# Two layers combining a bidirectional state-space scan with differential attention

A Trainium2 kernel in Tile, and a series of changes to it. Each change is traced through the code, then its result is given.

The kernel normalises 256 tokens of width 2048 and runs two layers, each with an input projection, a state-space branch, a four-pair differential attention branch, gating, an output projection and a layer norm. Weights stream through "raw" buffers, are split into high and low float32r halves, and each product is three matmuls accumulated in PSUM. Python generators called lanes trace the state-space and attention work between projection steps: every `step` ends in `side`, which advances lanes that are ready within a cost budget. All SBUF tiles come from one pool with tagged slots, so layer-norm inputs and scan states share "H", and seven kinds of 8 KiB tile and the 7 KiB W share three "a8" slots. Tile orders engines and DMAs from the traced reads and writes, and a slot passes on only when every accessor of its tile is done.

## The inputs

The reference program's inputs, by name, type and shape:

~~~text
x: float32 [1, 256, 2048]
ln_emb_g: float32 [2048]
ln_emb_b: float32 [2048]
w_in: float32 [2, 2048, 6144]
ssm_lam_re: float32 [2, 2, 64, 64]
ssm_lam_im: float32 [2, 2, 64, 64]
ssm_log_step: float32 [2, 2, 64]
ssm_b_re: float32 [2, 2, 64, 64, 16]
ssm_b_im: float32 [2, 2, 64, 64, 16]
ssm_c_re: float32 [2, 2, 64, 16, 64]
ssm_c_im: float32 [2, 2, 64, 16, 64]
ssm_d: float32 [2, 1024]
w_glu: float32 [2, 1024, 1024]
b_glu: float32 [2, 1024]
lambda_q1: float32 [2, 64]
lambda_k1: float32 [2, 64]
lambda_q2: float32 [2, 64]
lambda_k2: float32 [2, 64]
attn_norm_g: float32 [2, 128]
w_out: float32 [2, 2048, 2048]
ln_g: float32 [2, 2048]
ln_b: float32 [2, 2048]
~~~

## The kernel

This version passes the check below.

~~~python
import math
from contextlib import ExitStack
import concourse.bass as bass
import concourse.tile as tile
from concourse import mybir
from concourse._compat import with_exitstack
F32 = mybir.dt.float32
F32R = mybir.dt.float32r
AF = mybir.ActivationFunctionType
ALU = mybir.AluOpType
AX = mybir.AxisListType
D = 2048
S = 256
DEPTH = 2
G = 64
NK = 64
NH = 8
KT = 4
EPS = 1e-5
ALPHA = (2.0 * DEPTH) ** 0.25
TWO_PI = 2.0 * math.pi
MAGIC = 12582912.0
CW1 = 6.28125
CW2 = 1.9350051879882812e-3
CW3 = 3.0199159819567529e-7
C_ID, C_SEL, C_EYE, C_MF, C_MB, C_COS, C_SIN, C_HP, C_W = 0, 128, 192, 208, 209, 210, 466, 722, 723
RAW_BUFS = 4
SPLIT_AHEAD = 2
BUDGET = 1.45
@with_exitstack
def kernel_body(
    ctx: ExitStack,
    tc: tile.TileContext,
    x: bass.AP,
    ln_emb_g: bass.AP,
    ln_emb_b: bass.AP,
    w_in: bass.AP,
    ssm_lam_re: bass.AP,
    ssm_lam_im: bass.AP,
    ssm_log_step: bass.AP,
    ssm_b_re: bass.AP,
    ssm_b_im: bass.AP,
    ssm_c_re: bass.AP,
    ssm_c_im: bass.AP,
    ssm_d: bass.AP,
    w_glu: bass.AP,
    b_glu: bass.AP,
    lambda_q1: bass.AP,
    lambda_k1: bass.AP,
    lambda_q2: bass.AP,
    lambda_k2: bass.AP,
    attn_norm_g: bass.AP,
    w_out: bass.AP,
    ln_g: bass.AP,
    ln_b: bass.AP,
    consts: bass.AP,
    out: bass.AP,
):
    nc = tc.nc
    V, A, PE, GP, SY = nc.vector, nc.scalar, nc.tensor, nc.gpsimd, nc.sync
    mult, add, sub = ALU.mult, ALU.add, ALU.subtract
    sb = ctx.enter_context(tc.tile_pool(name="sb", bufs=1))
    pp = ctx.enter_context(tc.tile_pool(name="pp", bufs=1, space=bass.MemoryType.PSUM))
    def T(shape, tag, bufs=1, dt=F32):
        return sb.tile(shape, dt, tag=tag, name=tag, bufs=bufs)
    def PS(shape, tag, bufs):
        return pp.tile(shape, F32, tag=tag, name=tag, bufs=bufs)
    def tp_bank(shape):
        return PS(shape, "tp", 2)
    def ss_bank(shape):
        return PS(shape, "ss", 2)
    cst = T([128, C_W], "cst")
    SY.dma_start(cst, consts)
    ident = cst[:, C_ID:C_ID + 128]
    sel = cst[:, C_SEL:C_SEL + 64]
    eye = cst[:, C_EYE:C_EYE + 16]
    maskf = cst[:, C_MF:C_MF + 1]
    maskb = cst[:, C_MB:C_MB + 1]
    cos = cst[:, C_COS:C_COS + 256]
    sin = cst[:, C_SIN:C_SIN + 256]
    halfpi = cst[:, C_HP:C_HP + 1]
    mhalf = T([128, 2], "mhalf")
    GP.memset(mhalf, -0.5)
    xv = x[0].rearrange("(k j) d -> j k d", j=4)
    ov = out[0].rearrange("(k j) d -> j k d", j=4)
    xres = tc.dram_tile([S, D], F32, name="xres")
    rpart = tc.dram_tile([S, D], F32, name="rpart")
    u_dr = tc.dram_tile([1024, S], F32, name="u_dr")
    y_dr = tc.dram_tile([1024, S], F32, name="y_dr")
    tab_dr = tc.dram_tile([128, 5, 256], F32, name="tab_dr")
    tabs = {}
    jobs = []
    for l in range(DEPTH):
        for s in range(4):
            jobs += [(l, "in", 0, s), (l, "in", 1, s)]
        order = [2, 3]
        for hp in range(4):
            order += [8 + hp, 12 + hp, 16 + hp]
        order += list(range(20, 24)) + list(range(4, 8))
        for cb in order:
            jobs += [(l, "in", cb, s) for s in range(4)]
        for cb in range(8):
            jobs += [(l, "out", cb, 2), (l, "out", cb, 3)]
        for cb in range(4):
            jobs += [(l, "glu", cb, 0), (l, "glu", cb, 1)]
        for cb in range(8):
            jobs += [(l, "out", cb, 0), (l, "out", cb, 1)]
    raws, split = {}, {}
    def load(i):
        if i >= len(jobs):
            return
        l, kind, cb, s = jobs[i]
        src = {"in": w_in, "glu": w_glu, "out": w_out}[kind][l]
        raw = T([128, KT, 256], "raw", RAW_BUFS)
        SY.dma_start(
            raw,
            src[s * KT * 128:(s + 1) * KT * 128, cb * 256:(cb + 1) * 256].rearrange("(k p) c -> p k c", p=128),
        )
        raws[i] = raw
    def do_split(i):
        if i >= len(jobs):
            return
        raw = raws.pop(i)
        wh = T([128, KT, 256], "wh", SPLIT_AHEAD + 1, F32R)
        wl = T([128, KT, 256], "wl", SPLIT_AHEAD + 1, F32R)
        A.copy(wh, raw)
        V.tensor_tensor(wl, raw, wh.bitcast(F32), sub)
        split[i] = (wh, wl)
    def mm3(o, lh, ll, rh, rl, first, last):
        PE.matmul(o, lhsT=lh, rhs=rh, start=first, stop=False, skip_group_check=True)
        PE.matmul(o, lhsT=lh, rhs=rl, start=False, stop=False, skip_group_check=True)
        PE.matmul(o, lhsT=ll, rhs=rh, start=False, stop=last, skip_group_check=True)
    class Pair:
        def __init__(self):
            self.h = [T([128, 8, 256], f"xh{i}", 1, F32R) for i in range(1)]
            self.l = [T([128, 8, 256], f"xl{i}", 1, F32R) for i in range(1)]
        def more(self):
            self.h.append(T([128, 8, 256], "xh1", 1, F32R))
            self.l.append(T([128, 8, 256], "xl1", 1, F32R))
        def hi(self, kt):
            return self.h[kt // 8][:, kt % 8]
        def lo(self, kt):
            return self.l[kt // 8][:, kt % 8]
    def ln_tiles():
        h = T([128, 16 * 65 * 8], "H")
        r = h[:, 0:4096].rearrange("p (i d) -> p i d", i=2)
        return r, h[:, 4096:6144], h[:, 6144:8192]
    def load_gb(gt, bt, gsrc, bsrc):
        SY.dma_start(gt, gsrc.unsqueeze(0).to_broadcast([128, D]))
        SY.dma_start(bt, bsrc.unsqueeze(0).to_broadcast([128, D]))
    def ln_stats(r, i, c, st):
        V.bn_stats(st[:, i, c, :], r[:, i, c * 512:(c + 1) * 512])
    def ln_finish(r, gt, bt, st, dst):
        ms, rs = [], []
        for i in range(2):
            mv = T([128, 2], "mv", 2)
            V.bn_aggr(mv, st[:, i].rearrange("p c s -> p (c s)"))
            rstd = T([128, 1], "rstd", 2)
            GP.tensor_scalar(rstd, mv[:, 1:2], EPS, None, add)
            GP.tensor_tensor(rstd, rstd, mhalf[:, 0:1], ALU.pow)
            ms.append(mv)
            rs.append(rstd)
        X = None
        if dst is None:
            X = Pair()
            X.more()
        for c in range(4):
            cs = slice(c * 512, (c + 1) * 512)
            for i in range(2):
                V.scalar_tensor_tensor(r[:, i, cs], r[:, i, cs], ms[i][:, 0:1], gt[:, cs], sub, mult)
                V.scalar_tensor_tensor(r[:, i, cs], r[:, i, cs], rs[i], bt[:, cs], mult, add)
            if dst is None:
                SY.dma_start(xres[:, cs].rearrange("(i p) d -> p i d", p=128), r[:, :, cs])
                for k2 in range(2):
                    t = tp_bank([128, 2, 256])
                    for k in range(2):
                        kt = c * 4 + k2 * 2 + k
                        for i in range(2):
                            PE.transpose(t[:, k, i * 128:(i + 1) * 128], r[:, i, kt * 128:(kt + 1) * 128], ident)
                    kt = c * 4 + k2 * 2
                    h, lo_ = X.h[kt // 8][:, kt % 8:kt % 8 + 2], X.l[kt // 8][:, kt % 8:kt % 8 + 2]
                    A.copy(h, t)
                    V.tensor_tensor(lo_, t, h.bitcast(F32), sub)
            else:
                for j in range(4):
                    SY.dma_start(dst[j][:, cs], r[64 * (j % 2):64 * (j % 2) + 64, j // 2, cs])
        return X
    def ssm_tables():
        W = T([128, 14, 128], "a8", 3)
        tab = T([128, 16, 128], "a8", 3)
        lr, li, zr, zi, n, t0, sn, cn, ar, ai, nr, cr, ci, t1 = [W[:, i, :] for i in range(14)]
        ls = T([128, 2], "p_ls")
        for l in range(2):
            ps = slice(64 * l, 64 * l + 64)
            SY.dma_start(lr[ps].rearrange("g (d p) -> g d p", d=2), ssm_lam_re[l].rearrange("d g p -> g d p"))
            SY.dma_start(li[ps].rearrange("g (d p) -> g d p", d=2), ssm_lam_im[l].rearrange("d g p -> g d p"))
            for d in range(2):
                SY.dma_start(ls[ps, d:d + 1], ssm_log_step[l, d].unsqueeze(1))
        step = T([128, 2], "p_st")
        A.activation(step, ls, AF.Exp)
        for d in range(2):
            dsl = slice(64 * d, 64 * d + 64)
            V.tensor_scalar(zr[:, dsl], lr[:, dsl], step[:, d:d + 1], None, mult)
            V.tensor_scalar(zi[:, dsl], li[:, dsl], step[:, d:d + 1], None, mult)
        mag = t1
        A.activation(mag, zr, AF.Exp)
        V.tensor_scalar(n, zi, 1.0 / TWO_PI, MAGIC, mult, add)
        V.tensor_scalar(n, n, MAGIC, None, sub)
        for cw in (CW1, CW2, CW3):
            V.scalar_tensor_tensor(zi, n, -cw, zi, mult, add)
        V.tensor_scalar(zi, zi, 3.1415925, -3.1415925, ALU.min, ALU.max)
        A.activation(sn, zi, AF.Sin)
        A.activation(t0, zi, AF.Abs)
        A.activation(cn, t0, AF.Sin, bias=halfpi, scale=-1.0)
        V.tensor_tensor(ar, mag, cn, mult)
        V.tensor_tensor(ai, mag, sn, mult)
        V.tensor_scalar(nr, ar, 1.0, None, sub)
        den = zr
        V.tensor_tensor(den, lr, lr, mult)
        V.tensor_tensor(t0, li, li, mult)
        V.tensor_tensor(den, den, t0, add)
        V.tensor_tensor(cr, nr, lr, mult)
        V.tensor_tensor(t0, ai, li, mult)
        V.tensor_tensor(cr, cr, t0, add)
        V.tensor_tensor(ci, ai, lr, mult)
        V.tensor_tensor(t0, nr, li, mult)
        V.tensor_tensor(ci, ci, t0, sub)
        V.reciprocal(den, den)
        V.tensor_tensor(tab[:, 0, :], cr, den, mult)
        V.tensor_tensor(tab[:, 4, :], ci, den, mult)
        def cmul(dr, di, pr, pi, qr, qi):
            V.tensor_tensor(dr, pr, qr, mult)
            V.tensor_tensor(t0, pi, qi, mult)
            V.tensor_tensor(dr, dr, t0, sub)
            V.tensor_tensor(di, pr, qi, mult)
            V.tensor_tensor(t0, pi, qr, mult)
            V.tensor_tensor(di, di, t0, add)
        for m in range(1, 4):
            cmul(tab[:, m, :], tab[:, 4 + m, :], tab[:, m - 1, :], tab[:, 3 + m, :], ar, ai)
        V.tensor_copy(tab[:, 8, :], ar)
        V.tensor_copy(tab[:, 12, :], ai)
        for m in range(1, 4):
            cmul(tab[:, 8 + m, :], tab[:, 12 + m, :], tab[:, 7 + m, :], tab[:, 11 + m, :], ar, ai)
        for l in range(2):
            tt = T([128, 5, 256], "tab" if l == 0 else "kx")
            tv = tt[:, 0:4, :].rearrange("p t (g j) -> p t g j", j=4)
            lv = tt[:, 4, :].rearrange("p (v o r g) -> p v o r g", v=2, o=16, r=2)
            ls_ = slice(64 * l, 64 * l + 64)
            for q in range(4):
                t = tp_bank([128, 4, 64])
                for j in range(4):
                    PE.transpose(t[:, j, :], tab[ls_, 4 * q + j, :], ident[ls_, ls_])
                for half in range(2):
                    hs = slice(64 * half, 64 * half + 64)
                    src = t[hs].rearrange("p j g -> p g j")
                    if (half == 0) == (q < 2):
                        src = src[:, :, ::-1]
                    A.copy(tv[hs, q], src)
                if q >= 2:
                    src = t[:, 3, :].rearrange("p (o g) -> p o g", g=4)
                    A.copy(lv[:, q - 2, :, 0, :], src)
                    A.mul(lv[:, q - 2, :, 1, :], src, 1.0 if q == 2 else -1.0)
            if l == 0:
                tabs[0] = tt
            else:
                SY.dma_start(tab_dr, tt)
    cz = [T([128, 2, 8, 32], f"cz{i}") for i in range(2)]
    lt = [T([128, 8, 4, 16], f"lt{i}") for i in range(1)]
    for t in cz + lt:
        GP.memset(t, 0.0)
    class Ssm:
        pass
    ssm = {}
    def ssm_load(l):
        z = ssm[l] = Ssm()
        z.ublocks = 0
        if l == 0:
            z.tab = tabs[0]
        else:
            z.tab = T([128, 5, 256], "tab")
            SY.dma_start(z.tab, tab_dr)
        nat = T([128, 2, 1024], "a8", 3)
        for ri, src in enumerate((ssm_b_re, ssm_b_im)):
            SY.dma_start(nat[64 * ri:64 * ri + 64], src[l].rearrange("d g p c -> g d (p c)"))
        cn = T([128, 2, 8, 128], "a8", 3)
        for ri, src in enumerate((ssm_c_re, ssm_c_im)):
            for d in range(2):
                SY.dma_start(
                    cn[:, ri, :, 64 * d:64 * d + 64],
                    src[l, d].rearrange("(o g) c p -> (g c) o p", o=8),
                )
        z.dd = T([128, 16], "dd")
        GP.memset(z.dd, 0.0)
        for gi in range(4):
            SY.dma_start(
                z.dd[32 * gi:32 * gi + 16, :],
                ssm_d[l].rearrange("(q g c) -> g c q", g=4, c=16)[gi],
            )
        yield 0.0, 2
        z.B = T([128, 2, 64, 16], "bh")
        z.C = T([128, 2, 64, 16], "c8")
        natv = nat.rearrange("q d (p c) -> q (d p) c", c=16)
        Bv = z.B.rearrange("p r g c -> p (r g) c")
        for q in range(4):
            t = tp_bank([128, 4, 128])
            for c in range(4):
                PE.transpose(t[:, c, :], natv[:, :, 4 * q + c], ident)
            A.copy(Bv[:, :, 4 * q:4 * q + 4], t.rearrange("p c g -> p g c"))
            yield 0.0, 1
        Cv = z.C.rearrange("p r (o g) c -> p r o (g c)", o=8)
        for ri in range(2):
            for q in range(2):
                t = tp_bank([128, 4, 128])
                for o in range(4):
                    PE.transpose(t[:, o, :], cn[:, ri, 4 * q + o, :], ident)
                A.mul(Cv[:, ri, 4 * q:4 * q + 4, :], t, 1.0 if ri == 0 else -1.0)
                yield 0.0, 1
    def part(w, z, o, tr, M, m0, m1, op, r):
        gs = slice(8 * o, 8 * o + 8)
        x2 = T([128, 8, 4, 16], "x2")
        for dst, a, m in ((x2, tr + 1, m1), (w[:, r], tr, m0)):
            t = z.tab[:, a, 32 * o:32 * o + 32].rearrange("p (g j) -> p g j", j=4)
            V.tensor_tensor(dst, t.unsqueeze(3).to_broadcast([128, 8, 4, 16]),
                            M[:, m, gs, :].unsqueeze(2).to_broadcast([128, 8, 4, 16]), mult)
        V.tensor_tensor(w[:, r], w[:, r], x2, op)
    def ssm_in(l):
        z = ssm[l]
        z.H = T([128, 16 * 65 * 8], "H").rearrange("p (q k r g) -> p q k r g", q=16, r=2, g=4)
        z.kx = T([128, 16, 7, 16], "kx")
        z.U = T([128, 32, 64], "a8", 3)
        ws = {}
        def wt(o, ri):
            return z.H[:, 2 * o + ri, 0:64].rearrange("p k r g -> p (k r g)").rearrange("p (a b) -> p a b", a=4)
        def trans(o, ri):
            t = tp_bank([128, 4, 128])
            for pr in range(4):
                PE.transpose(t[:, pr, :], ws[o][:, ri, 2 * pr:2 * pr + 2].rearrange("p g j c -> p (g j c)"), ident)
            A.copy(wt(o, ri), t)
        def kernels(o):
            w, c_ = ws[o], cz[o % 2]
            k_ps = tp_bank([128, 2, 64])
            for g in range(8):
                for ri in range(2):
                    gi = g % 4
                    PE.matmul(k_ps[32 * gi:32 * gi + 32, g // 4, :], lhsT=c_[:, ri, g, :],
                              rhs=w[:, ri, g].rearrange("p j c -> p (j c)"),
                              start=ri == 0, stop=ri == 1, tile_position=(0, 32 * gi))
            kx = z.kx[:, 2 * o:2 * o + 2].rearrange("p q m c -> p q (m c)")
            A.activation(kx[:, :, 0:64], k_ps, AF.Copy, scale=maskf)
            A.activation(kx[:, :, 64:112], k_ps[:, :, 16:64], AF.Copy, scale=maskb)
            V.scalar_tensor_tensor(kx[:, :, 48:64], k_ps[:, :, 0:16], maskb, kx[:, :, 48:64], mult, add)
        def states(o):
            ps = []
            for g2 in range(2):
                rows = slice(64 * g2, 64 * g2 + 64)
                s_ = ss_bank([128, 2, 4, 64])
                ps.append(s_)
                for ri in range(2):
                    w = wt(o, ri)
                    for pr in range(4):
                        u = z.U[rows, 4 * o + pr, :]
                        for d in range(2):
                            ds = slice(64 * d, 64 * d + 64)
                            PE.matmul(s_[ds, ri, pr, :], lhsT=w[rows, pr, ds],
                                      rhs=u if d == 0 else u[:, ::-1], start=True, stop=True)
            for g2 in range(2):
                for q in range(2):
                    A.copy(z.H[:, 2 * o + q, 1:65, :, g2::2].rearrange("p k r g -> p r g k"),
                           ps[g2][:, :, 2 * q:2 * q + 2, :])
        done = 0
        for o in range(10):
            if o < 8:
                w = ws[o] = T([128, 2, 8, 4, 16], "w4", 2)
                part(w, z, o, 0, z.B, 0, 1, sub, 0)
                gs = slice(8 * o, 8 * o + 8)
                GP.tensor_copy(cz[o % 2][0:64, :, :, 0:16], z.C[0:64, :, gs, :])
                GP.tensor_copy(cz[o % 2][64:128, :, :, 16:32], z.C[64:128, :, gs, :])
            if 0 < o <= 8:
                trans(o - 1, 1)
                kernels(o - 1)
            yield 1.8, 1
            if o < 8:
                part(ws[o], z, o, 0, z.B, 1, 0, add, 1)
                trans(o, 0)
            while done < o and done < 2 * z.ublocks:
                states(done)
                done += 1
                yield 1.8 if done == 1 else 0.3, 1
            if o == 8:
                kd = z.kx[:, :, 3, :]
                t = T([128, 16, 16], "x2")
                V.tensor_tensor(t, eye.unsqueeze(1).to_broadcast([128, 16, 16]),
                                z.dd.unsqueeze(2).to_broadcast([128, 16, 16]), mult)
                V.tensor_tensor(kd, kd, t, add)
            yield 1.8, 1
        while done < 8:
            if done < 2 * z.ublocks:
                states(done)
                done += 1
            yield 0.1, 1
        GP.memset(z.H[:, :, 0], 0.0)
    def ssm_scan(l):
        z = ssm[l]
        lam = z.tab[:, 4, :].rearrange("p (v q e) -> p v q e", v=2, q=16)
        for s in range(1, 64):
            h = z.H[:, :, s].rearrange("p q r g -> p q (r g)")
            nx = z.H[:, :, s + 1]
            a = T([128, 2, 16, 2, 4], "sa", 2)
            V.tensor_tensor(a.rearrange("p v q r g -> p v q (r g)"), lam,
                            h.unsqueeze(1).to_broadcast([128, 2, 16, 8]), mult)
            V.tensor_tensor(a[:, 0], a[:, 0], nx, add)
            V.tensor_tensor(nx, a[:, 0], a[:, 1, :, ::-1, :], add)
            yield 0.72, 0
    def ssm_out(l):
        z = ssm[l]
        y4s = {}
        hcs = T([128, 2, 2, 2, 4, 64], "bh")
        z.yT = z.yh = None
        selv = sel.rearrange("p (a b c) -> p a b c", a=2, b=2)
        ws = {}
        lps = {}
        def toep(o):
            lp = tp_bank([128, 2, 4, 2, 16])
            for q in range(2):
                kx = z.kx[:, 2 * o + q].rearrange("p m c -> p (m c)")
                for j in range(4):
                    for g2 in range(2):
                        PE.matmul(lp[64 * g2:64 * g2 + 64, q, j], lhsT=kx[:, 16 * (3 - j):16 * (3 - j) + 64],
                                  rhs=selv[:, :, g2, :], start=True, stop=True)
            for q in range(2):
                for g2 in range(2):
                    rows = slice(64 * g2, 64 * g2 + 64)
                    A.copy(lt[0][rows, 4 * q + g2:4 * q + 4:2], lp[rows, q].rearrange("p j g c -> p g j c"))
        def outputs(o):
            yp = ss_bank([128, 4, 64])
            w, hc = ws[o], hcs[:, o % 2]
            for g in range(8):
                dst = yp[64 * (g % 2):64 * (g % 2) + 64, g // 2, :]
                for ri in range(2):
                    PE.matmul(dst, lhsT=w[:, ri, g].rearrange("p j c -> p (j c)"),
                              rhs=hc[:, g // 4, ri, g % 4, :], start=ri == 0, stop=False)
                PE.matmul(dst, lhsT=lt[0][:, g].rearrange("p j c -> p (j c)"),
                          rhs=z.U[:, 4 * o + g // 2, :], start=False, stop=True)
            if o % 2 == 0:
                y4s[o // 2] = T([128, 8, 64], "ub", 2)
            A.copy(y4s[o // 2][:, 4 * (o % 2):4 * (o % 2) + 4, :], yp)
        yv = y_dr.rearrange("(q g c) (j k) -> g j c q k", g=2, c=16, j=4)
        def ready(n):
            for g2 in range(2):
                for j in range(4):
                    SY.dma_start(yv[g2, j][:, 8 * n:8 * n + 8], y4s[n][64 * g2 + 16 * j:64 * g2 + 16 * j + 16])
        def load_y():
            z.yT = T([128, 8, 256], "a8", 3)
            for n in range(2):
                SY.dma_start(z.yT[:, 4 * n:4 * n + 4],
                             y_dr[512 * n:512 * n + 512].rearrange("(o p) t -> p o t", p=128))
        def split_y():
            z.yh = T([128, 8, 256], "bh", 1, F32R)
            z.yl = T([128, 8, 256], "c8", 1, F32R)
            for c in range(4):
                cs = slice(2 * c, 2 * c + 2)
                A.activation(z.yT[:, cs], z.yT[:, cs], AF.Gelu_apprx_tanh)
            for c in range(4):
                cs = slice(2 * c, 2 * c + 2)
                A.copy(z.yh[:, cs], z.yT[:, cs])
                V.tensor_tensor(z.yl[:, cs], z.yT[:, cs], z.yh[:, cs].bitcast(F32), sub)
        for o in range(9):
            if o < 8:
                w = ws[o] = T([128, 2, 8, 4, 16], "w4", 2)
                part(w, z, o, 2, z.C, 0, 1, add, 0)
                for q in range(2):
                    hc = hcs[:, o % 2, q]
                    src = z.H[:, 2 * o + q, 0:64]
                    A.copy(hc[0:64], src[0:64].rearrange("p k r g -> p r g k"))
                    A.copy(hc[64:128], src[64:128, ::-1].rearrange("p k r g -> p r g k"))
            if o > 0:
                outputs(o - 1)
                if o % 2 == 0:
                    ready(o // 2 - 1)
            yield 1.8, 1
            if o < 8:
                part(ws[o], z, o, 2, z.C, 1, 0, sub, 1)
                toep(o)
                yield 1.8, 1
        load_y()
        yield 0.0, 2
        split_y()
        yield 2.0, 0
    swap = list(range(8, 16)) + list(range(0, 8)) + list(range(16, 32))
    def lam_of(l):
        t = T([128, 4, 64], "lv", 1)
        for i, src in enumerate((lambda_q1, lambda_k1, lambda_q2, lambda_k2)):
            SY.dma_start(t[:, i, :], src[l:l + 1, :].to_broadcast([128, 64]))
        tv = t.rearrange("p (m k) d -> p m k d", m=2)
        V.tensor_tensor(tv[:, :, 0, :], tv[:, :, 0, :], tv[:, :, 1, :], mult)
        s2 = T([128, 2], "ls2", 2)
        V.tensor_reduce(s2, tv[:, :, 0, :], AX.X, add)
        e2 = T([128, 2], "le2", 2)
        A.activation(e2, s2, AF.Exp)
        neg = T([128, 1], "nlam", 2)
        init = 0.8 - 0.6 * math.exp(-0.3 * l)
        V.scalar_tensor_tensor(neg, e2[:, 1:2], -init, e2[:, 0:1], add, sub)
        gs = T([128, 1], "gsc", 2)
        SY.dma_start(gs, attn_norm_g[l].unsqueeze(1))
        V.tensor_scalar(gs, gs, 1.0 - init, None, mult)
        return neg, gs
    def rotary(ps, tag, scale, store):
        qs = T([128, 2, 256], "qs")
        A.activation(qs, ps, AF.Copy, scale=scale)
        yield 0.0, 1
        sh = T([128, 2, 256], "sh")
        qr = store[tag] = T([128, 2, 256], tag)
        cb = cos.unsqueeze(1).to_broadcast([128, 2, 256])
        sb_ = sin.unsqueeze(1).to_broadcast([128, 2, 256])
        V.stream_shuffle(sh, qs, swap)
        V.tensor_tensor(qr, qs, cb, mult)
        yield 1.2, 1
        V.tensor_tensor(sh, sh, sb_, mult)
        V.tensor_tensor(qr, qr, sh, add)
        yield 1.2, 0
    def head(hp, h, store, v, oT, neg, gsc):
        if h:
            yield 0.0, 3
        qr, kr = store["qr"], store["kr"]
        sc = PS([128, 2, 2, 256], "sc", 1)
        for m in range(2):
            rows = slice(64 * m, 64 * m + 64)
            for i in range(2):
                PE.matmul(sc[:, m, i, :], lhsT=qr[rows, h, i * 128:(i + 1) * 128], rhs=kr[rows, h, :],
                          start=True, stop=True)
        yield 0.0, 1
        mx = T([128, 4], "mx", 2)
        V.tensor_reduce(mx, sc.rearrange("p m i k -> p (m i) k"), AX.X, ALU.max, negate=True)
        e = T([128, 2, 2, 256], "e4")
        sm = T([128, 4], "sm", 2)
        for m in range(2):
            for i in range(2):
                c = 2 * m + i
                A.activation(e[:, m, i, :], sc[:, m, i, :], AF.Exp, bias=mx[:, c:c + 1], accum_out=sm[:, c:c + 1])
        yield 1.2, 1
        rc = T([128, 4], "rc", 2)
        V.reciprocal(rc, sm)
        V.scalar_tensor_tensor(rc[:, 2:4], sm[:, 0:2], neg, rc[:, 2:4], mult, mult)
        for i in range(2):
            V.scalar_tensor_tensor(e[:, 0, i, :], e[:, 1, i, :], rc[:, 2 + i:3 + i], e[:, 0, i, :], mult, add)
        yield 0.9, 1
        tw = tp_bank([128, 2, 256])
        for i in range(2):
            for k in range(2):
                PE.transpose(tw[:, k, i * 128:(i + 1) * 128], e[:, 0, i, k * 128:(k + 1) * 128], ident)
        wT = T([128, 2, 256], "wT")
        A.copy(wT, tw)
        yield 0.0, 1
        o = ss_bank([128, 2, 128])
        for i in range(2):
            for k in range(2):
                PE.matmul(o[:, i, :], lhsT=wT[:, k, i * 128:(i + 1) * 128], rhs=v[:, k, h * 128:(h + 1) * 128],
                          start=k == 0, stop=k == 1)
        ms = T([128, 2], "ms", 2)
        sq = T([128, 2, 128], "sq")
        for i in range(2):
            A.activation(sq[:, i, :], o[:, i, :], AF.Square, scale=rc[:, i:i + 1], accum_out=ms[:, i:i + 1])
        GP.tensor_scalar(ms, ms, 1.0 / 128.0, EPS, mult, add)
        GP.tensor_tensor(ms, ms, mhalf, ALU.pow)
        GP.tensor_tensor(ms, ms, rc[:, 0:2], mult)
        on = T([128, 2, 128], "on")
        for i in range(2):
            A.activation(on[:, i, :], o[:, i, :], AF.Copy, scale=ms[:, i:i + 1])
        yield 0.0, 1
        t = tp_bank([128, 256])
        for i in range(2):
            PE.transpose(t[:, i * 128:(i + 1) * 128], on[:, i, :], ident)
        A.activation(oT[:, 2 * hp + h, :], t, AF.Copy, scale=gsc)
        yield 0.0, 0
    lanes = []
    clock = [0, 0.0]
    class Lane:
        def __init__(self, gen, prio, after=None):
            self.gen, self.prio, self.at, self.done, self.after = gen, prio, 0, False, after
            lanes.append(self)
            lanes.sort(key=lambda a: a.prio)
        def one(self):
            try:
                cost, gap = next(self.gen)
            except StopIteration:
                self.done = True
                lanes.remove(self)
                return 0.0
            self.at = clock[0] + gap
            return cost
        def ready(self):
            return self.at <= clock[0] and (self.after is None or self.after.done)
    def side(budget):
        clock[0] += 1
        clock[1] = min(clock[1] + budget, budget)
        moved = True
        while moved and clock[1] > 0:
            moved = False
            for a in list(lanes):
                if clock[1] > 0 and a.ready() and not a.done:
                    clock[1] -= a.one()
                    moved = True
                    break
    def finish(lane):
        while not lane.done:
            if lane.after is not None:
                finish(lane.after)
            lane.one()
    r, gt, bt = ln_tiles()
    for j in range(4):
        SY.dma_start(r[64 * (j % 2):64 * (j % 2) + 64, j // 2, :], xv[j])
    load_gb(gt, bt, ln_emb_g, ln_emb_b)
    for i in range(RAW_BUFS):
        load(i)
    st = T([128, 2, 4, 6], "st")
    for i in range(2):
        for c in range(4):
            ln_stats(r, i, c, st)
    for i in range(SPLIT_AHEAD):
        do_split(i)
        load(RAW_BUFS + i)
    X = ln_finish(r, gt, bt, st, None)
    ssm_tables()
    ji = 0
    def step(fn, budget=BUDGET):
        nonlocal ji
        do_split(ji + SPLIT_AHEAD)
        load(ji + SPLIT_AHEAD + RAW_BUFS)
        wh, wl = split.pop(ji)
        fn(wh, wl)
        ji += 1
        side(budget)
    def acc_bank():
        return PS([128, 2, 256], "acc", 2)
    def sub_step(acc, s, hi, lo, k0, k1, tok_major=False, budget=BUDGET):
        def fn(wh, wl):
            for m in range(2):
                ms = slice(m * 128, (m + 1) * 128)
                for k in range(KT):
                    kt = s * KT + k
                    first, last = m == 0 and kt == k0, kt == k1
                    if tok_major:
                        mm3(acc[:, m, :], hi(kt)[:, ms], lo(kt)[:, ms], wh[:, k, :], wl[:, k, :], first, last)
                    else:
                        mm3(acc[:, m, :], wh[:, k, ms], wl[:, k, ms], hi(kt), lo(kt), first, last)
        step(fn, budget)
    def block(hi, lo, n=4, tok_major=False):
        acc = acc_bank()
        for s in range(n):
            sub_step(acc, s, hi, lo, 0, n * KT - 1, tok_major)
        return acc
    l_load = Lane(ssm_load(0), 1)
    for l in range(DEPTH):
        finish(l_load)
        z = ssm[l]
        l_in = Lane(ssm_in(l), 3)
        uview = u_dr.rearrange("(q g c) (j k) -> g j c q k", g=2, c=16, j=4)
        l_in.one()
        def u_done(b, acc):
            ub = T([128, 2, 256], "ub", 2)
            A.copy(ub, acc)
            SY.dma_start(u_dr[256 * b:256 * b + 256].rearrange("(o p) t -> p o t", p=128), ub)
            for g2 in range(2):
                for j in range(4):
                    SY.dma_start(z.U[64 * g2 + 16 * j:64 * g2 + 16 * j + 16, 8 * b:8 * b + 8],
                                 uview[g2, j][:, 8 * b:8 * b + 8])
            z.ublocks = b + 1
        hi, lo = X.hi, X.lo
        acc2 = [acc_bank(), acc_bank()]
        for s in range(4):
            for b in range(2):
                sub_step(acc2[b], s, hi, lo, 0, 15)
                if s == 3:
                    u_done(b, acc2[b])
        for b in (2, 3):
            u_done(b, block(hi, lo))
        neg, gsc = lam_of(l)
        l_scan = Lane(ssm_scan(l), 5, after=l_in)
        oT = T([128, 8, 256], "a8", 3)
        store = {}
        heads = []
        for hp in range(4):
            acc = block(hi, lo)
            for a in heads:
                finish(a)
            rq = Lane(rotary(acc, "qr", 0.125, store), 0)
            rq.one()
            acc = block(hi, lo)
            finish(rq)
            rk = Lane(rotary(acc, "kr", 1.0, store), 0)
            rk.one()
            acc = block(hi, lo, tok_major=True)
            v = T([128, 2, 256], "v", 2)
            A.copy(v, acc)
            finish(rk)
            if hp == 0:
                l_out = Lane(ssm_out(l), 4, after=l_scan)
            heads = [Lane(head(hp, h, store, v, oT, neg, gsc), 1 + 0.1 * h) for h in range(2)]
        for b in range(4):
            acc = block(hi, lo)
            if b == 3:
                for a in heads:
                    finish(a)
            sg = T([128, 2, 256], "qs" if b == 3 else "sh")
            A.activation(sg, acc, AF.Silu)
            V.tensor_tensor(oT[:, 2 * b:2 * b + 2, :], oT[:, 2 * b:2 * b + 2, :], sg, mult)
        sgs = T([128, 8, 256], "a8", 3)
        for b in range(4):
            acc = block(hi, lo)
            A.activation(sgs[:, 2 * b:2 * b + 2, :], acc, AF.Silu)
        M = Pair()
        for c in range(4):
            cs = slice(2 * c, 2 * c + 2)
            A.copy(M.h[0][:, cs], oT[:, cs])
            V.tensor_tensor(M.l[0][:, cs], oT[:, cs], M.h[0][:, cs].bitcast(F32), sub)
        for cb in range(8):
            cs = slice(cb * 256, (cb + 1) * 256)
            xr = T([128, 2, 256], "xr", 2)
            SY.dma_start(xr, xres[:, cs].rearrange("(i p) d -> p i d", p=128))
            acc = acc_bank()
            for s in (0, 1):
                sub_step(acc, s, M.hi, M.lo, 0, 7, tok_major=True)
            V.scalar_tensor_tensor(xr, xr, ALPHA, acc, mult, add)
            SY.dma_start(rpart[:, cs].rearrange("(i p) d -> p i d", p=128), xr)
        finish(l_out)
        V.tensor_tensor(sgs, sgs, z.yT, mult)
        bg = T([128, 8], "bg", 2)
        SY.dma_start(bg, b_glu[l].rearrange("(o p) -> p o", p=128))
        M.more()
        for b in range(4):
            acc = block(lambda k: z.yh[:, k], lambda k: z.yl[:, k], 2)
            for m in range(2):
                o = 2 * b + m
                sg = T([128, 256], "sq")
                A.activation(sg, acc[:, m, :], AF.Sigmoid, bias=bg[:, o:o + 1])
                V.tensor_tensor(sg, sg, sgs[:, o, :], mult)
                A.copy(M.h[1][:, o, :], sg)
                V.tensor_tensor(M.l[1][:, o, :], sg, M.h[1][:, o, :].bitcast(F32), sub)
        r, gt, bt = ln_tiles()
        load_gb(gt, bt, ln_g[l], ln_b[l])
        st = T([128, 2, 4, 6], "st")
        if l + 1 < DEPTH:
            l_load = Lane(ssm_load(l + 1), 1)
        for cb in range(8):
            cs = slice(cb * 256, (cb + 1) * 256)
            xr = T([128, 2, 256], "xr", 2)
            SY.dma_start(xr, rpart[:, cs].rearrange("(i p) d -> p i d", p=128))
            acc = acc_bank()
            for s in (2, 3):
                sub_step(acc, s, M.hi, M.lo, 8, 15, tok_major=True)
            V.tensor_tensor(r[:, :, cs], xr, acc, add)
            if cb % 2:
                for i in range(2):
                    ln_stats(r, i, cb // 2, st)
        X = ln_finish(r, gt, bt, st, None if l + 1 < DEPTH else ov)
def _constants():
    import numpy as np
    f32 = np.float32
    c = np.zeros((128, C_W), f32)
    c[:, C_ID:C_ID + 128] = np.eye(128)
    for g in range(4):
        for d in range(2):
            for i in range(16):
                p = 32 * g + 16 * d + i
                c[p, C_SEL + 16 * g + i] = 1
                if d == 0:
                    c[p, C_EYE + i] = 1
                    c[p, C_MF] = 1
                else:
                    c[p, C_MB] = 1
    inv = f32(500000.0) ** (-np.arange(0, 16, 2, dtype=f32) / f32(16))
    t = np.arange(256)
    pos = (4 * (t % 64) + t // 64).astype(f32)
    ang = (inv.astype(f32)[:, None] * pos[None, :]).astype(f32)
    c[:, C_COS:C_COS + 256] = 1
    for m in range(2):
        c[64 * m:64 * m + 8, C_COS:C_COS + 256] = np.cos(ang)
        c[64 * m + 8:64 * m + 16, C_COS:C_COS + 256] = np.cos(ang)
        c[64 * m:64 * m + 8, C_SIN:C_SIN + 256] = -np.sin(ang)
        c[64 * m + 8:64 * m + 16, C_SIN:C_SIN + 256] = np.sin(ang)
    c[:, C_HP] = math.pi / 2
    return c
_INS = ['x', 'ln_emb_g', 'ln_emb_b', 'w_in', 'ssm_lam_re', 'ssm_lam_im', 'ssm_log_step',
        'ssm_b_re', 'ssm_b_im', 'ssm_c_re', 'ssm_c_im', 'ssm_d', 'w_glu', 'b_glu',
        'lambda_q1', 'lambda_k1', 'lambda_q2', 'lambda_k2', 'attn_norm_g', 'w_out', 'ln_g', 'ln_b']
_OUTS = [((1, S, D), 'float32')]
def kernel(**inputs):
    import numpy as _np
    import concourse.bacc as _bacc
    import concourse.tile as _tile
    from concourse import mybir as _mybir
    from concourse.bass_utils import run_bass_kernel_spmd as _run
    nc = _bacc.Bacc("TRN2", target_bir_lowering=False, num_devices=1)
    arrays, args = {}, []
    for name in _INS + ['consts']:
        a = _constants() if name == 'consts' else _np.ascontiguousarray(inputs[name])
        arrays[f"in_{name}_dram"] = a
        args.append(nc.dram_tensor(f"in_{name}_dram", a.shape, _mybir.dt.from_np(a.dtype), kind="ExternalInput").ap())
    for i, (shape, dtype) in enumerate(_OUTS):
        dt = _mybir.dt.from_np(_np.dtype(dtype))
        args.append(nc.dram_tensor(f"out_{i}_dram", shape, dt, kind="ExternalOutput").ap())
    with _tile.TileContext(nc) as tc:
        kernel_body(tc, *args)
    r = _run(nc, [arrays], core_ids=[0])
    got = tuple(r.results[0][f"out_{i}_dram"] for i in range(len(_OUTS)))
    return got[0]
~~~

## The check

Each version is built for the chip and then run in the instruction-level simulator with its race detector on. The run must end, and the outputs must be finite and agree with the reference within bounds. A version can fail by a data race (a PSUM bank conflict among them), a semaphore race, a deadlock, NaN or inf, wrong values, a read of memory that it has not written, or a refusal by the build. The simulator fills memory that was never written with NaN and refuses most reads of bytes that still belong to an earlier tile. Tile gives a tile its slot at its first write; tiles of one tag take their slots in the order in which the code first writes them, while other ready work may be reordered; a deadlock over slots is found when the kernel is built.

## Change 1, to the kernel above

~~~diff
--- before.py
+++ after.py
@@ -150,7 +150,7 @@
         SY.dma_start(bt, bsrc.unsqueeze(0).to_broadcast([128, D]))
     def ln_stats(r, i, c, st):
         V.bn_stats(st[:, i, c, :], r[:, i, c * 512:(c + 1) * 512])
-    def ln_finish(r, gt, bt, st, dst):
+    def ln_finish(r, gt, bt, st, dst, box):
         ms, rs = [], []
         for i in range(2):
             mv = T([128, 2], "mv", 2)
@@ -162,7 +162,7 @@
             rs.append(rstd)
         X = None
         if dst is None:
-            X = Pair()
+            X = box[0] = Pair()
             X.more()
         for c in range(4):
             cs = slice(c * 512, (c + 1) * 512)
@@ -181,6 +181,7 @@
                     h, lo_ = X.h[kt // 8][:, kt % 8:kt % 8 + 2], X.l[kt // 8][:, kt % 8:kt % 8 + 2]
                     A.copy(h, t)
                     V.tensor_tensor(lo_, t, h.bitcast(F32), sub)
+                yield c
             else:
                 for j in range(4):
                     SY.dma_start(dst[j][:, cs], r[64 * (j % 2):64 * (j % 2) + 64, j // 2, cs])
@@ -237,14 +238,21 @@
             V.tensor_tensor(di, di, t0, add)
         for m in range(1, 4):
             cmul(tab[:, m, :], tab[:, 4 + m, :], tab[:, m - 1, :], tab[:, 3 + m, :], ar, ai)
+            yield 1.2, 1
         V.tensor_copy(tab[:, 8, :], ar)
         V.tensor_copy(tab[:, 12, :], ai)
         for m in range(1, 4):
             cmul(tab[:, 8 + m, :], tab[:, 12 + m, :], tab[:, 7 + m, :], tab[:, 11 + m, :], ar, ai)
+            yield 1.2, 1
         for l in range(2):
-            tt = T([128, 5, 256], "tab" if l == 0 else "kx")
-            tv = tt[:, 0:4, :].rearrange("p t (g j) -> p t g j", j=4)
-            lv = tt[:, 4, :].rearrange("p (v o r g) -> p v o r g", v=2, o=16, r=2)
+            if l == 0:
+                tt = T([128, 5, 256], "tab")
+                rows = [tt[:, q, :] for q in range(5)]
+            else:
+                tt = [T([128, 2, 256], "v", 2) for _ in range(2)] + [T([128, 1, 256], "sq")]
+                rows = [tt[q // 2][:, q % 2, :] for q in range(5)]
+            tv = [rows[q].rearrange("p (g j) -> p g j", j=4) for q in range(4)]
+            lv = rows[4].rearrange("p (v o r g) -> p v o r g", v=2, o=16, r=2)
             ls_ = slice(64 * l, 64 * l + 64)
             for q in range(4):
                 t = tp_bank([128, 4, 64])
@@ -255,15 +263,17 @@
                     src = t[hs].rearrange("p j g -> p g j")
                     if (half == 0) == (q < 2):
                         src = src[:, :, ::-1]
-                    A.copy(tv[hs, q], src)
+                    A.copy(tv[q][hs], src)
                 if q >= 2:
                     src = t[:, 3, :].rearrange("p (o g) -> p o g", g=4)
                     A.copy(lv[:, q - 2, :, 0, :], src)
                     A.mul(lv[:, q - 2, :, 1, :], src, 1.0 if q == 2 else -1.0)
+                yield 0.0, 1
             if l == 0:
                 tabs[0] = tt
             else:
-                SY.dma_start(tab_dr, tt)
+                for q in range(3):
+                    SY.dma_start(tab_dr[:, 2 * q:min(2 * q + 2, 5)], tt[q])
     cz = [T([128, 2, 8, 32], f"cz{i}") for i in range(2)]
     lt = [T([128, 8, 4, 16], f"lt{i}") for i in range(1)]
     for t in cz + lt:
@@ -274,11 +284,9 @@
     def ssm_load(l):
         z = ssm[l] = Ssm()
         z.ublocks = 0
-        if l == 0:
-            z.tab = tabs[0]
-        else:
-            z.tab = T([128, 5, 256], "tab")
-            SY.dma_start(z.tab, tab_dr)
+        if l:
+            tabs[l] = T([128, 5, 256], "tab")
+            SY.dma_start(tabs[l], tab_dr)
         nat = T([128, 2, 1024], "a8", 3)
         for ri, src in enumerate((ssm_b_re, ssm_b_im)):
             SY.dma_start(nat[64 * ri:64 * ri + 64], src[l].rearrange("d g p c -> g d (p c)"))
@@ -325,9 +333,9 @@
         V.tensor_tensor(w[:, r], w[:, r], x2, op)
     def ssm_in(l):
         z = ssm[l]
+        z.tab = tabs[l]
         z.H = T([128, 16 * 65 * 8], "H").rearrange("p (q k r g) -> p q k r g", q=16, r=2, g=4)
         z.kx = T([128, 16, 7, 16], "kx")
-        z.U = T([128, 32, 64], "a8", 3)
         ws = {}
         def wt(o, ri):
             return z.H[:, 2 * o + ri, 0:64].rearrange("p k r g -> p (k r g)").rearrange("p (a b) -> p a b", a=4)
@@ -589,15 +597,18 @@
             self.at = clock[0] + gap
             return cost
         def ready(self):
-            return self.at <= clock[0] and (self.after is None or self.after.done)
+            return not self.done and self.at <= clock[0] and (self.after is None or self.after.done)
     def side(budget):
         clock[0] += 1
         clock[1] = min(clock[1] + budget, budget)
+        for a in list(lanes):
+            if a.prio < 2 and a.ready():
+                clock[1] -= a.one()
         moved = True
         while moved and clock[1] > 0:
             moved = False
             for a in list(lanes):
-                if clock[1] > 0 and a.ready() and not a.done:
+                if a.prio >= 2 and a.ready():
                     clock[1] -= a.one()
                     moved = True
                     break
@@ -619,8 +630,8 @@
     for i in range(SPLIT_AHEAD):
         do_split(i)
         load(RAW_BUFS + i)
-    X = ln_finish(r, gt, bt, st, None)
-    ssm_tables()
+    box = {}
+    ln = ln_finish(r, gt, bt, st, None, box)
     ji = 0
     def step(fn, budget=BUDGET):
         nonlocal ji
@@ -649,13 +660,18 @@
         for s in range(n):
             sub_step(acc, s, hi, lo, 0, n * KT - 1, tok_major)
         return acc
-    l_load = Lane(ssm_load(0), 1)
     for l in range(DEPTH):
-        finish(l_load)
+        next(ln)
+        X = box[0]
+        if l == 0:
+            l_load = Lane(ssm_load(0), 1)
+            l_load.one()
+            l_tab = Lane(ssm_tables(), 1)
+        else:
+            finish(l_load)
         z = ssm[l]
-        l_in = Lane(ssm_in(l), 3)
+        z.U = T([128, 32, 64], "a8", 3)
         uview = u_dr.rearrange("(q g c) (j k) -> g j c q k", g=2, c=16, j=4)
-        l_in.one()
         def u_done(b, acc):
             ub = T([128, 2, 256], "ub", 2)
             A.copy(ub, acc)
@@ -672,6 +688,10 @@
                 sub_step(acc2[b], s, hi, lo, 0, 15)
                 if s == 3:
                     u_done(b, acc2[b])
+            if s < 3:
+                next(ln)
+            if s == 2:
+                l_in = Lane(ssm_in(l), 3, after=l_tab)
         for b in (2, 3):
             u_done(b, block(hi, lo))
         neg, gsc = lam_of(l)
@@ -752,7 +772,9 @@
             if cb % 2:
                 for i in range(2):
                     ln_stats(r, i, cb // 2, st)
-        X = ln_finish(r, gt, bt, st, None if l + 1 < DEPTH else ov)
+        ln = ln_finish(r, gt, bt, st, None if l + 1 < DEPTH else ov, box)
+    for _ in ln:
+        pass
 def _constants():
     import numpy as np
     f32 = np.float32
~~~

The change makes ln_finish and ssm_tables generators, interleaves them with the first projection blocks, and stages layer 1's table in "v" and "sq" tiles. Two things are to be checked: whether every sub_step reads only X.h and X.l chunks that ln_finish has already written, and whether nat, cn, W, tab and z.U can take the three "a8" slots in first-write order.

For chunk c, `ln_finish` writes kt = 4c to 4c + 3 of X.h and X.l and then reaches `yield c`. The `next(ln)` ahead of the s loop runs chunk 0 and fills `box[0]`; `if s < 3:` runs chunk s + 1 after both blocks of s. `sub_step` at s reads kt = s * KT + k, which is chunk s alone, and blocks 2 and later follow all four chunks. Every read follows its write in both layers.

`l_load.one()` loads nat and cn into two "a8" slots. The first `side` call resumes ssm_tables: the load of lr gives W the third, and the write of `tab[:, 0, :]`, fourth, waits. nat's transposes come in calls 2 to 5 and need nat, ident and "tp" banks; ssm_tables takes no "tp" bank before call 7, and the norm chunks between hold no "a8" tile. This ready work passes the waiting write, so tab takes nat's slot. W's last reader is the final `cmul`, call 6. z.U, first written after call 7, needs W's or cn's slot, and neither waits for z.U.

Verdict: it passes the check.

Result: the version passed the check.

## Change 2, on top of change 1

~~~diff
--- before.py
+++ after.py
@@ -185,9 +185,8 @@
             else:
                 for j in range(4):
                     SY.dma_start(dst[j][:, cs], r[64 * (j % 2):64 * (j % 2) + 64, j // 2, cs])
-        return X
     def ssm_tables():
-        W = T([128, 14, 128], "a8", 3)
+        W = T([128, 14, 128], "kx")
         tab = T([128, 16, 128], "a8", 3)
         lr, li, zr, zi, n, t0, sn, cn, ar, ai, nr, cr, ci, t1 = [W[:, i, :] for i in range(14)]
         ls = T([128, 2], "p_ls")
@@ -205,6 +204,7 @@
             V.tensor_scalar(zi[:, dsl], li[:, dsl], step[:, d:d + 1], None, mult)
         mag = t1
         A.activation(mag, zr, AF.Exp)
+        yield 1.0, 1
         V.tensor_scalar(n, zi, 1.0 / TWO_PI, MAGIC, mult, add)
         V.tensor_scalar(n, n, MAGIC, None, sub)
         for cw in (CW1, CW2, CW3):
@@ -213,6 +213,7 @@
         A.activation(sn, zi, AF.Sin)
         A.activation(t0, zi, AF.Abs)
         A.activation(cn, t0, AF.Sin, bias=halfpi, scale=-1.0)
+        yield 1.0, 1
         V.tensor_tensor(ar, mag, cn, mult)
         V.tensor_tensor(ai, mag, sn, mult)
         V.tensor_scalar(nr, ar, 1.0, None, sub)
@@ -226,6 +227,7 @@
         V.tensor_tensor(ci, ai, lr, mult)
         V.tensor_tensor(t0, nr, li, mult)
         V.tensor_tensor(ci, ci, t0, sub)
+        yield 2.0, 1
         V.reciprocal(den, den)
         V.tensor_tensor(tab[:, 0, :], cr, den, mult)
         V.tensor_tensor(tab[:, 4, :], ci, den, mult)
@@ -671,6 +673,7 @@
             finish(l_load)
         z = ssm[l]
         z.U = T([128, 32, 64], "a8", 3)
+        l_in = Lane(ssm_in(l), 3, after=l_tab)
         uview = u_dr.rearrange("(q g c) (j k) -> g j c q k", g=2, c=16, j=4)
         def u_done(b, acc):
             ub = T([128, 2, 256], "ub", 2)
@@ -688,10 +691,7 @@
                 sub_step(acc2[b], s, hi, lo, 0, 15)
                 if s == 3:
                     u_done(b, acc2[b])
-            if s < 3:
-                next(ln)
-            if s == 2:
-                l_in = Lane(ssm_in(l), 3, after=l_tab)
+            next(ln, None)
         for b in (2, 3):
             u_done(b, block(hi, lo))
         neg, gsc = lam_of(l)
~~~

The change moves W to tag "kx", adds three yields to ssm_tables, creates the ssm_in lane before the first projection steps, and advances ln after each s. Two things are to be checked: whether W has released "kx" when z.kx is first written, and whether z.H can obtain the "H" slot in layer 1 given ln_finish's remaining reads of r, gt and bt.

W is 14 × 128 × 4 = 7,168 bytes and z.kx 16 × 7 × 16 × 4 = 7,168, both on the single "kx" slot. W's last access is the final `cmul`; the steps after it read tab, not W. ssm_in(0) is gated by `after=l_tab`, so kernels(0), the first writer of z.kx, is traced after W is finished with. "kx" is free in time.

In layer 1 l_tab is already done, so `l_in` is ready from the first `side` call. Its first resume stops at `yield 1.8, 1`; its second, after s == 0, b == 1, traces trans(0, 0), whose `A.copy(wt(o, ri), t)` is z.H's first write. Only chunk 0 of `ln` is behind it; chunks 1 to 3 still read r, gt and bt in the one "H" slot. The copy waits and keeps a "tp" bank. Chunk 1 passes through the other bank, then trans(0, 1) takes that one and waits for z.H too. Next in "tp" order is k_ps of kernels(0), behind it chunk 2's t. Chunk 2 cannot transpose r, "H" is never released, neither copy runs, and the circle is closed.

Verdict: it deadlocks.

Result: the version deadlocked.

~~~text
DeadlockException: Deadlock detected!
Tile w4_6960 (needed by I-6963, InstTensorTensor from kernel.py::333) is waiting for a slot of tag 'w4' (without tag= or offset=, a tile's tag is its name) of pool 'sb' (bufs=2); all of that tag's slots are held by w4_6742, w4_6838.
Tile x2_7072 (needed by I-7073, InstTensorTensor from kernel.py::333) is waiting for a slot of tag 'x2' (without tag= or offset=, a tile's tag is its name) of pool 'sb' (bufs=1); all of that tag's slots are held by x2_6961.
Tile H_6740 (needed by I-6788, InstTensorCopy from kernel.py::348) is waiting for a slot of tag 'H' (without tag= or offset=, a tile's tag is its name) of pool 'sb' (bufs=1); all of that tag's slots are held by H_6084.
[cut]
~~~

## Change 3, on top of change 1

This one passes the check and is taken as given; some later changes start from it.

~~~diff
--- before.py
+++ after.py
@@ -57,6 +57,7 @@
     out: bass.AP,
 ):
     nc = tc.nc
+    ctx.enter_context(tc.manual_schedule())
     V, A, PE, GP, SY = nc.vector, nc.scalar, nc.tensor, nc.gpsimd, nc.sync
     mult, add, sub = ALU.mult, ALU.add, ALU.subtract
     sb = ctx.enter_context(tc.tile_pool(name="sb", bufs=1))
@@ -185,9 +186,8 @@
             else:
                 for j in range(4):
                     SY.dma_start(dst[j][:, cs], r[64 * (j % 2):64 * (j % 2) + 64, j // 2, cs])
-        return X
     def ssm_tables():
-        W = T([128, 14, 128], "a8", 3)
+        W = T([128, 14, 128], "kx")
         tab = T([128, 16, 128], "a8", 3)
         lr, li, zr, zi, n, t0, sn, cn, ar, ai, nr, cr, ci, t1 = [W[:, i, :] for i in range(14)]
         ls = T([128, 2], "p_ls")
@@ -205,6 +205,7 @@
             V.tensor_scalar(zi[:, dsl], li[:, dsl], step[:, d:d + 1], None, mult)
         mag = t1
         A.activation(mag, zr, AF.Exp)
+        yield 1.0, 1
         V.tensor_scalar(n, zi, 1.0 / TWO_PI, MAGIC, mult, add)
         V.tensor_scalar(n, n, MAGIC, None, sub)
         for cw in (CW1, CW2, CW3):
@@ -213,6 +214,7 @@
         A.activation(sn, zi, AF.Sin)
         A.activation(t0, zi, AF.Abs)
         A.activation(cn, t0, AF.Sin, bias=halfpi, scale=-1.0)
+        yield 1.0, 1
         V.tensor_tensor(ar, mag, cn, mult)
         V.tensor_tensor(ai, mag, sn, mult)
         V.tensor_scalar(nr, ar, 1.0, None, sub)
@@ -226,6 +228,7 @@
         V.tensor_tensor(ci, ai, lr, mult)
         V.tensor_tensor(t0, nr, li, mult)
         V.tensor_tensor(ci, ci, t0, sub)
+        yield 2.0, 1
         V.reciprocal(den, den)
         V.tensor_tensor(tab[:, 0, :], cr, den, mult)
         V.tensor_tensor(tab[:, 4, :], ci, den, mult)
~~~

## Change 4, on top of change 3

~~~diff
--- before.py
+++ after.py
@@ -57,7 +57,6 @@
     out: bass.AP,
 ):
     nc = tc.nc
-    ctx.enter_context(tc.manual_schedule())
     V, A, PE, GP, SY = nc.vector, nc.scalar, nc.tensor, nc.gpsimd, nc.sync
     mult, add, sub = ALU.mult, ALU.add, ALU.subtract
     sb = ctx.enter_context(tc.tile_pool(name="sb", bufs=1))
~~~

The change removes tc.manual_schedule(), so that Tile schedules the instructions, with W under tag "kx" and the added ssm_tables yields kept. Two things are to be checked: whether z.kx's first write waits for W's release of the "kx" slot without blocking the work that frees it, and whether nat, cn, tab and z.U can share three "a8" slots under reordering.

W and z.kx are both 7,168 bytes on the one "kx" slot. ssm_tables pauses for the ninth time right after its final `cmul`, so W's last access falls in `side` call 9; the eight pauses after it read tab, and l_tab ends in call 18. ssm_in(0) is gated by `after=l_tab`, so z.kx's first write, in kernels(0), is traced later. A waiting write there holds a "tp" bank for k_ps. The instructions that free W are vector and scalar work on lr, li, ls, halfpi and tab, and none needs a "tp" bank, z.H or z.kx. They run regardless, and "kx" passes on.

nat and cn take two "a8" slots in `l_load.one()`. tab is first written in call 4 and takes the third without waiting. z.U is fourth, first written by `u_done(0, ...)` after call 7, and reordering does not swap first writes within a tag. nat's last transposes are in call 5; they need ident and "tp" banks, which ssm_tables first requests in call 10, and they read neither tab nor z.U. nat's release therefore serves z.U.

Verdict: it passes the check.

Result: the version passed the check.

## Change 5, on top of change 3

~~~diff
--- before.py
+++ after.py
@@ -57,7 +57,6 @@
     out: bass.AP,
 ):
     nc = tc.nc
-    ctx.enter_context(tc.manual_schedule())
     V, A, PE, GP, SY = nc.vector, nc.scalar, nc.tensor, nc.gpsimd, nc.sync
     mult, add, sub = ALU.mult, ALU.add, ALU.subtract
     sb = ctx.enter_context(tc.tile_pool(name="sb", bufs=1))
@@ -187,7 +186,7 @@
                 for j in range(4):
                     SY.dma_start(dst[j][:, cs], r[64 * (j % 2):64 * (j % 2) + 64, j // 2, cs])
     def ssm_tables():
-        W = T([128, 14, 128], "kx")
+        W = T([128, 14, 128], "a8", 3)
         tab = T([128, 16, 128], "a8", 3)
         lr, li, zr, zi, n, t0, sn, cn, ar, ai, nr, cr, ci, t1 = [W[:, i, :] for i in range(14)]
         ls = T([128, 2], "p_ls")
~~~

The change removes tc.manual_schedule() and moves W from tag "kx" back to "a8" with three buffers, keeping the added yields in ssm_tables. Two things are to be checked: whether the transposes that free nat can run ahead of a tab write waiting for an "a8" slot, and whether z.U's first write in u_done obtains a slot after nat, cn, W and tab.

nat and cn take two "a8" slots in `l_load.one()`, and the load of lr gives W the third in the first `side` call. `V.tensor_tensor(tab[:, 0, :], cr, den, mult)` is fourth, in call 4. nat's transposes come in calls 2 to 5, so the last group stands after that write. Ahead of it in "tp" order are chunk 2's two banks, filled by transposes of r that follow vector work standing after tab's write. None of this reads tab or needs an "a8" slot, and ssm_tables takes its first "tp" bank in call 10. Tile schedules this ready work past the waiting write; nat is read out and tab takes its slot.

z.U is fifth, first written by the DMAs of `u_done(0, ...)` after call 7, when cn, W and tab hold the slots. cn's transposes fill calls 6 to 9, and W's final `cmul` is call 9. They need "tp" banks, z.C and tab, and nothing reads z.U before ssm_in(0), gated until call 18. `A.copy(ub, acc)` frees the accumulator without z.U. cn and W are released unhindered, so z.U gets a slot.

Verdict: it passes the check.

Result: the version passed the check.

## Change 6, on top of change 3

~~~diff
--- before.py
+++ after.py
@@ -57,7 +57,6 @@
     out: bass.AP,
 ):
     nc = tc.nc
-    ctx.enter_context(tc.manual_schedule())
     V, A, PE, GP, SY = nc.vector, nc.scalar, nc.tensor, nc.gpsimd, nc.sync
     mult, add, sub = ALU.mult, ALU.add, ALU.subtract
     sb = ctx.enter_context(tc.tile_pool(name="sb", bufs=1))
@@ -674,6 +673,7 @@
             finish(l_load)
         z = ssm[l]
         z.U = T([128, 32, 64], "a8", 3)
+        l_in = Lane(ssm_in(l), 3, after=l_tab)
         uview = u_dr.rearrange("(q g c) (j k) -> g j c q k", g=2, c=16, j=4)
         def u_done(b, acc):
             ub = T([128, 2, 256], "ub", 2)
~~~

The change removes tc.manual_schedule() and adds a Lane for ssm_in(l) right after z.U is made, leaving the creation at s == 2 in place. Two things are to be checked: whether z.H and z.kx stay consistent with two ssm_in(l) lanes on one z, and whether z.H's first write can obtain the "H" slot given ln_finish's remaining reads of r, gt and bt.

Each ssm_in body executes `z.H = T(...)` and `z.kx = T(...)` on the same z, while `wt`, `states` and `kernels` look these names up at each call. When the second lane starts, the names move to new tiles. What the first lane stored until then stays in a tile that ssm_scan never reads, because `after=l_in` names the second lane. A wrong value or a read of unwritten bytes that this makes needs a run, while the schedule is drawn first.

In layer 1 l_tab is done, so the first lane is ready at once. Its second resume, after s == 0, b == 1, traces trans(0, 0), whose `A.copy(wt(o, ri), t)` first writes z.H. Chunks 1 to 3 of `ln` come later and read r, gt and bt in the single "H" slot, so the copy waits and keeps one of two "tp" banks. Chunk 1 passes through the other; trans(0, 1) then takes it and waits on z.H too. k_ps of kernels(0) is next for a bank, and chunk 2's t stands behind it. Chunk 2 cannot transpose r, "H" stays held, and both copies wait forever.

Verdict: it deadlocks.

Result: the version deadlocked.

~~~text
DeadlockException: Deadlock detected!
Tile w4_7614 (needed by I-7617, InstTensorTensor from kernel.py::333) is waiting for a slot of tag 'w4' (without tag= or offset=, a tile's tag is its name) of pool 'sb' (bufs=2); all of that tag's slots are held by w4_7396, w4_7492.
Tile x2_7726 (needed by I-7727, InstTensorTensor from kernel.py::333) is waiting for a slot of tag 'x2' (without tag= or offset=, a tile's tag is its name) of pool 'sb' (bufs=1); all of that tag's slots are held by x2_7615.
Tile H_7394 (needed by I-7442, InstTensorCopy from kernel.py::348) is waiting for a slot of tag 'H' (without tag= or offset=, a tile's tag is its name) of pool 'sb' (bufs=1); all of that tag's slots are held by H_6738.
[cut]
~~~

## Change 7, on top of change 1

~~~diff
--- before.py
+++ after.py
@@ -185,9 +185,8 @@
             else:
                 for j in range(4):
                     SY.dma_start(dst[j][:, cs], r[64 * (j % 2):64 * (j % 2) + 64, j // 2, cs])
-        return X
     def ssm_tables():
-        W = T([128, 14, 128], "a8", 3)
+        W = T([128, 14, 128], "kx")
         tab = T([128, 16, 128], "a8", 3)
         lr, li, zr, zi, n, t0, sn, cn, ar, ai, nr, cr, ci, t1 = [W[:, i, :] for i in range(14)]
         ls = T([128, 2], "p_ls")
~~~

The change moves W in ssm_tables from tag "a8" to tag "kx" and removes return X from the generator ln_finish. Two things are to be checked: whether nat, cn, tab and z.U can take the three "a8" slots in first-write order, and whether W fits the "kx" slot and releases it before z.kx is first written.

`l_load.one()` loads nat and cn into two "a8" slots. The first `side` call runs ssm_tables without pause through the first `cmul`, so tab is first written there and takes the third slot at once. z.U is fourth, first written by `u_done(0, ...)` after call 7. nat's transposes fill calls 2 to 5 and need ident and "tp" banks; ssm_tables takes its first "tp" bank in call 7. They read neither tab nor z.U, so nat's slot comes free and z.U takes it.

W is 14 × 128 × 4 = 7,168 bytes and z.kx 16 × 7 × 16 × 4 = 7,168, so W fits. Layer 1's table is staged in "v" and "sq", which leaves W and z.kx alone on "kx" in layer 0. W is last read by the final `cmul`, call 6; l_tab ends in call 15, and `after=l_tab` holds ssm_in(0) until then, so kernels(0) writes z.kx later. W's readers need no "tp" bank and no z.kx, so the slot is released. The lost `return X` changes nothing, since the loop reads `box[0]`.

Verdict: it passes the check.

Result: the version passed the check.
